# A change to a kernel

A Trainium2 kernel in Tile for eight cores. Each change is traced through the code before it is run; then its result is given, and at the end why.

## The inputs

From the reference program:

~~~python
D_MODEL = 1024
BATCH = 1
SEQ = 256
DEPTH = 1
MLA_HEADS = 8
MLA_Q_LORA = 384
MLA_KV_LORA = 256
MLA_DN = 64
MLA_DR = 32
MLA_DV = 64
ROPE_THETA = 10000.0
Q_BLOCK = 128
SSM_HEADS = 16
SSM_HEAD_DIM = 64
SSM_D_INNER = SSM_HEADS * SSM_HEAD_DIM
SSM_GROUPS = 4
SSM_STATE = 64
SSM_CONV = 5
SSM_CHUNK = 128
SSM_CONV_DIM = SSM_D_INNER + 2 * SSM_GROUPS * SSM_STATE
CNV_CH = 512
CNV_WIDTH = 31
N_EXPERTS = 32
TOP_K = 4
D_FF = 1024
SWIGLU_LIMIT = 7.0
SWIGLU_ALPHA = 1.702
MOE_BLOCK = 128
DN_ALPHA = (2 * DEPTH) ** 0.25
DN_BETA = (8 * DEPTH) ** -0.25
IN_SIZES = (MLA_Q_LORA, MLA_KV_LORA, MLA_DR,
            SSM_D_INNER, SSM_CONV_DIM, 2 * SSM_HEADS,
            CNV_CH, CNV_CH,
            3 * D_MODEL)
N_IN = sum(IN_SIZES)
kernel_name = "hybrid_mla_ssd_conformer_moe_deepnorm"
~~~

The reference program's inputs, by name, type and shape, before any split over the cores:

~~~text
x: bfloat16 [1, 256, 1024]
w_in: bfloat16 [1, 1024, 7360]
b_in: bfloat16 [1, 7360]
mla_q_norm: bfloat16 [1, 384]
mla_kv_norm: bfloat16 [1, 256]
mla_w_uq: bfloat16 [1, 384, 768]
mla_w_ukv: bfloat16 [1, 256, 1024]
w_br_attn: bfloat16 [1, 512, 1024]
ssm_conv_w: bfloat16 [1, 5, 1536]
ssm_conv_b: bfloat16 [1, 1536]
ssm_dt_bias: bfloat16 [1, 2, 16]
ssm_a_log: bfloat16 [1, 2, 16]
ssm_d: bfloat16 [1, 16]
ssm_norm: bfloat16 [1, 1024]
w_br_ssm: bfloat16 [1, 1024, 1024]
cnv_dw_w: bfloat16 [1, 31, 512]
cnv_dw_b: bfloat16 [1, 512]
cnv_ln_g: bfloat16 [1, 512]
cnv_ln_b: bfloat16 [1, 512]
w_br_conv: bfloat16 [1, 512, 1024]
b_br_conv: bfloat16 [1, 1024]
w_out: bfloat16 [1, 1024, 1024]
ln1_g: bfloat16 [1, 1024]
ln1_b: bfloat16 [1, 1024]
router_w: bfloat16 [1, 1024, 32]
router_b: bfloat16 [1, 32]
moe_w_gate_up: bfloat16 [1, 32, 1024, 2048]
moe_b_gate_up: bfloat16 [1, 32, 2048]
moe_w_down: bfloat16 [1, 32, 1024, 1024]
moe_b_down: bfloat16 [1, 32, 1024]
ln2_g: bfloat16 [1, 1024]
ln2_b: bfloat16 [1, 1024]
~~~

## The kernel

This version passes the check below. Parts that the changes do not touch are left out, as marked.

~~~python
import ml_dtypes
import numpy as np
import concourse.bass as bass
from concourse import mybir
BF = mybir.dt.bfloat16
F32 = mybir.dt.float32
H = mybir.dt.float16
I32 = mybir.dt.int32
ALU = mybir.AluOpType
ACT = mybir.ActivationFunctionType
AX = mybir.AxisListType
EIGHT = ("core_a", "core_b", "hbm")
GROUPS = [list(range(8))]
ALPHA = 2.0 ** 0.25
C = 96
def input_shard_spec():
    s = EIGHT
    return {
        "mla_q_norm": (None, s), "mla_kv_norm": (None, s),
        "mla_w_uq": (None, None, s), "mla_w_ukv": (None, None, s),
        "w_br_attn": (None, None, s), "w_br_ssm": (None, None, s), "w_br_conv": (None, None, s),
        "ssm_dt_bias": (None, None, s), "ssm_a_log": (None, None, s), "ssm_d": (None, s), "ssm_norm": (None, s),
        "cnv_dw_w": (None, None, s), "cnv_dw_b": (None, s), "cnv_ln_g": (None, s), "cnv_ln_b": (None, s),
        "b_br_conv": (None, s), "w_out": (None, None, s),
        "moe_w_gate_up": (None, s, None, None), "moe_b_gate_up": (None, s, None),
        "moe_w_down": (None, s, None, None), "moe_b_down": (None, s, None), "ln2_g": (None, s), "ln2_b": (None, s),
    }
def _consts():
    i = np.arange(128)
    cb = np.zeros((128, 896), np.float32)
    cb[:, 0:128] = np.eye(128)
    cb[:, 128:256] = (i[:, None] <= i[None, :])
    cb[:, 256:384] = (i[:, None] >= i[None, :])
    cb[:, 384:512] = (i[:, None] < i[None, :])
    cb[:, 512:640] = i[None, :]
    cb[:, 640:768] = np.where(i[:, None] <= i[None, :], 0.0, -1e30)
    cb[:, 768:896] = np.where(i[:, None] >= i[None, :], 0.0, -1e30)
    cf = np.zeros((128, 128), np.float32)
    pos = (np.arange(256)[:, None] * 10000.0 ** (-np.arange(0, 32, 2) / 32.0)[None, :]).astype(np.float32)
    cos, sin = np.cos(pos), np.sin(pos)
    for t in range(2):
        c, s = cos[t * 128:(t + 1) * 128], sin[t * 128:(t + 1) * 128]
        cf[:, 32 * t:32 * t + 16] = c
        cf[:, 32 * t + 16:32 * t + 32] = c
        cf[:, 64 + 32 * t:64 + 32 * t + 16] = -s
        cf[:, 64 + 32 * t + 16:64 + 32 * t + 32] = s
    return cb.astype(ml_dtypes.bfloat16), cf
def kernel(tc, ins, outs):
    nc = tc.nc
    v, sc, gp, pe, sy = nc.vector, nc.scalar, nc.gpsimd, nc.tensor, nc.sync
    cb_np, cf_np = _consts()
    cb_d, cf_d = nc.inline_tensor(cb_np, name="kconsts_b"), nc.inline_tensor(cf_np, name="kconsts_f")
    pid = sy.partition_id()
# ... lines 54 to 56 left out
    b_in = ins["b_in"]
    def mm(out, l, r, first, last):
        return pe.matmul(out, lhsT=l, rhs=r, start=first, stop=last)
    def gather(out, src):
        with tc.collective(replica_groups=GROUPS, shared_outs=[out[:]], sems=1) as cc:
            (r,) = cc.sems
            inc = cc.remote_dma_broadcast_einops(out[:], src[:], remote_sem=r, repeat="R p f -> S p R f")
            cc.wait_inc(r, inc, acquire=[out[:]])
    def payload(pool, n, name, tag=""):
        snd = pool.tile([128, n], I32, name=name + "s")
        rcv = pool.tile([128, 8, n], I32, name=name + "r", tag=tag or name + "r")
        return snd, rcv
    wp = tc.alloc_tile_pool(name="wp", bufs=2)
    cp = tc.alloc_tile_pool(name="cp", bufs=1)
    pp = tc.alloc_tile_pool(name="pp", bufs=8, space=bass.MemoryType.PSUM)
    def ps(shape, dt=F32, name="ps"):
        return pp.tile(shape, dt, name=name, tag="ps")
    wgu, wdn = {}, {}
    def expert_tiles(e, pool):
        wgu[e] = pool.tile([128, 8, 2048], BF, name=f"wgu{e}", tag="wgu")
        wdn[e] = pool.tile([128, 8, 1024], BF, name=f"wdn{e}", tag="wdn")
    stream = []
    def paced(dst, src):
        d = sy.dma_start(out=dst, in_=src)
        shape = dst.shape
        size, run = 2, 2 * shape[-1]
        for n in shape:
            size *= n
        cost = size / (330e3 if run >= 512 else 180e3)
        k, tot = len(stream) - 1, 0.0
        while k >= 0 and tot < 2.4:
            tot += stream[k][1]
            k -= 1
        if k >= 0:
            tc.add_manual_dep(d.ins, stream[k][0].ins.name,
                              mybir.DependencyInfo(mybir.DependencyClass.Sync, mybir.DependencyReason.DATA),
                              reason="load stream depth")
        stream.append((d, cost))
    def load_gu(e):
        src = ins["moe_w_gate_up"][0, e].rearrange("(k p) n -> p k n", p=128)
        for k in range(8):
            for n in range(2):
                paced(wgu[e][:, k, n * 1024:n * 1024 + 1024], src[:, k, n * 1024:n * 1024 + 1024])
    def load_dn(e):
        src = ins["moe_w_down"][0, e].rearrange("(k p) n -> p k n", p=128)
        for k in range(8):
            paced(wdn[e][:, k, :], src[:, k, :])
    cb = cp.tile([128, 896], BF, name="cb")
    cf = cp.tile([128, 128], F32, name="cf")
    ident = cp.tile([128, 128], F32, name="ident")
    identb, triu, tril, triu_s = (cb[:, 128 * q:128 * q + 128] for q in range(4))
    iota = cb[:, 512:512 + C]
    negu, negl = cb[:, 640:768], cb[:, 768:896]
    onesb = cp.tile([128, 128], BF, name="onesb")
    half = cp.tile([128, 16], F32, name="half")
    lnb = cp.tile([128, 4, 128], F32, name="lnb")
    x1own = cp.tile([128, 2, 128], F32, name="x1own")
    g4w = cp.tile([128, 8, 204], I32, name="g4w")
    g4 = g4w[:].bitcast(BF)
    cst = cp.tile([128, 2, 32], F32, name="cst")
    gbc = cp.tile([128, 16], F32, name="gbc")
    bgu = cp.tile([128, 2048], BF, name="bgu")
    bdn = cp.tile([4, 1024], BF, name="bdn")
    identh = cp.tile([128, 128], H, name="identh")
    pb = tc.alloc_tile_pool(name="pb", bufs=1, side="right")
    p1 = tc.alloc_tile_pool(name="p1", bufs=1)
    def T(shape, dt, name, tag=""):
        return p1.tile(shape, dt, name=name, tag=tag or name)
    def B(shape, dt, name, tag=""):
        return pb.tile(shape, dt, name=name, tag=tag or name)
    sc.preload_act_table_set("natural_log_exp_and_others")
    xsb = T([128, 2, 1024], BF, "xsb", tag="tga")
    xv = ins["x"][0].rearrange("(t p) d -> p t d", p=128)
    sy.dma_start(out=xsb[:, 0, :], in_=xv[:, 0, :])
    sc.dma_start(out=cb[:, 0:128], in_=cb_d[:, 0:128])
    sc.dma_start(out=xsb[:, 1, :], in_=xv[:, 1, :])
    wc = T([128, 8, 96], BF, "wc")
    paced(wc[:, :, 0:48], win[:, :, bass.ds(pid * 48, 48)])
    paced(wc[:, :, 64:96], win[:, :, bass.ds(pid * 32 + 384, 32)])
    vra = T([128, 128], BF, "vra")
    vrb = T([128, 128], BF, "vrb")
    vrc = B([128, 128], BF, "vrc")
    vrd = B([16, 128], BF, "vrd")
    for q in (vra[:], vrb[:], vrc[:]):
        gp.memset(q, 0.0)
    grp_g = pid_g // 2
    grp = pid // 2
    def row(dst, src, eng=None):
        (eng or gp).dma_start(out=dst, in_=src)
    row(vra[0:1, 0:48], b_in[0:1, bass.ds(pid * 48, 48)], sy)
    row(vra[0:1, 64:96], b_in[0:1, bass.ds(pid * 32 + 384, 32)], sy)
    row(vra[1:2, 0:48], ins["mla_q_norm"][0:1, :])
    row(vra[1:2, 64:96], ins["mla_kv_norm"][0:1, :])
    row(vra[2:3, 0:64].rearrange("o (r c) -> o r c", c=32),
        b_in[0:1, 640:5824].rearrange("o (r c) -> o r c", c=2592)[:, :, 0:32])
    row(vra[3:4, 0:4], ins["ssm_dt_bias"][0].rearrange("d h -> (d h)")[None, :])
    row(vra[3:4, 4:8], ins["ssm_a_log"][0].rearrange("d h -> (d h)")[None, :])
    row(vra[3:4, 8:10], ins["ssm_d"][0:1, :])
    sc.dma_start(out=cb[:, 128:896], in_=cb_d[:, 128:896])
# ... lines 156 to 175 left out
    row(vrb[8:9, :].rearrange("o (r c) -> o r c", c=64),
        ins["ssm_conv_b"][0:1, 1024:1536].rearrange("o (r c) -> o r c", c=256)[:, :, bass.ds(grp_g * 64, 64)])
    row(vrb[7:8, :], ins["ssm_conv_b"][0:1, bass.ds(pid_g * 128, 128)])
    wbc = T([128, 8, 128], BF, "wbc", tag="d")
    paced(wbc[:, :, 0:64], win[:, :, bass.ds(grp * 64 + 2720, 64)])
    paced(wbc[:, :, 64:128], win[:, :, bass.ds(grp * 64 + 2976, 64)])
    row(vrb[9:10, :], ins["ssm_norm"][0:1, :], sy)
    row(vrb[10:11, 64:128], ins["cnv_ln_g"][0:1, :], sy)
    row(vrb[11:12, 64:128], ins["cnv_ln_b"][0:1, :], sy)
    row(cf[:], cf_d[:], sy)
    wqk = T([128, 8, 224], BF, "wqk")
    v.memset(wqk[:], 0.0)
    paced(wqk[0:48, :, 0:96], ins["mla_w_uq"][0].rearrange("(r p) f -> p r f", p=48))
    paced(wqk[64:96, :, 96:224], ins["mla_w_ukv"][0].rearrange("(r p) f -> p r f", p=32))
    wz = T([128, 8, 128], BF, "wz", tag="e")
    paced(wz[:], win[:, :, bass.ds(pid * 128 + 672, 128)])
    wg = B([128, 8, 3, 128], BF, "wg", tag="f")
    for j in range(3):
        paced(wg[:, :, j, :], win[:, :, bass.ds(pid * 128 + 4288 + 1024 * j, 128)])
    wb = B([128, 8, 128], BF, "wb")
    paced(wb[0:64], ins["w_br_attn"][0].rearrange("(r p) f -> p r f", p=64))
# ... lines 197 to 201 left out
    xown = B([128, 2, 128], BF, "xown")
    paced(xown[:], xv[:, :, bass.ds(pid * 128, 128)])
    rwv = ins["router_w"][0].rearrange("(r p) e -> p r e", p=128)
    rwb = B([128, 8, 32], BF, "rwb")
    paced(rwb[:], rwv)
    rwo = B([128, 32], BF, "rwo")
    paced(rwo[:], ins["router_w"][0][bass.ds(pid * 128, 128), :])
    row(vrc[3:4, :], ins["b_br_conv"][0:1, :], sy)
    row(vrc[0:3, :], b_in[0:1, 4288:7360].rearrange("o (r c) -> (o r) c", c=1024)[:, bass.ds(pid * 128, 128)], sy)
    row(vrc[4:5, :], ins["ln1_g"][0:1, bass.ds(pid * 128, 128)], sy)
    row(vrc[5:6, :], ins["ln1_b"][0:1, bass.ds(pid * 128, 128)], sy)
    row(vrc[6:7, :], ins["ln2_g"][0:1, :], sy)
    row(vrc[7:8, :], ins["ln2_b"][0:1, :], sy)
    row(vrc[8:9, 0:32], ins["router_b"][0:1, :], sy)
    row(vrd[0:8, :], ins["ln1_g"][0].rearrange("(r p) -> r p", p=128), sy)
    row(vrd[8:16, :], ins["ln1_b"][0].rearrange("(r p) -> r p", p=128), sy)
    v.memset(bgu[:], 0.0)
    for e in range(2):
        expert_tiles(e, wp)
        load_gu(e)
        load_dn(e)
    row(bgu[0:4, :], ins["moe_b_gate_up"][0], sy)
    row(bdn[:], ins["moe_b_down"][0], sy)
    def bcast(out, vr_, r, c0, n, first, last):
        return mm(out, identb[:, r:r + 1].to_broadcast([128, 128]), vr_[:, c0:c0 + n], first, last)
    def colbias(out, vr_, r, c0, m, n, first, last):
        return mm(out, vr_[:, c0:c0 + m], identb[:, r:r + 1].to_broadcast([128, n]), first, last)
    v.memset(onesb[:], 1.0)
    v.memset(half[:], -0.5)
    v.memset(wc[:, :, 48:64], 0.0)
    v.tensor_copy(out=identh[:], in_=identb)
    ii = T([128, 64], BF, "ii")
    v.tensor_copy(out=ii[0:64, :], in_=identb[0:64, 0:64])
    v.tensor_copy(out=ii[64:128, :], in_=identb[64:128, 64:128])
    order1 = tc.manual_schedule(engines={mybir.EngineType.PE})
    order1.__enter__()
    xT = T([128, 8, 256], BF, "xT")
    for h in range(2):
        px = ps([128, 4, 256], BF)
# ... lines 241 to 246 left out
        else:
            sc.copy(out=xT[:, 4:8, :], in_=px[:])
    def proj(w, m=128, last=True):
        o = ps([128, 256])
        for k in range(8):
            mm(o[0:m, :], w(k), xT[:, k, :], k == 0, last and k == 7)
        return o
# ... lines 254 to 262 left out
    sc.activation(out=csq[:], in_=pc[0:96, :], func=ACT.Square, bias=va[0:96, 0:1])
# ... lines 264 to 282 left out
    sc.activation(out=nA[:], in_=dtb[:, 4:8], func=ACT.Exp)
# ... lines 284 to 292 left out
    sc.activation(out=dneg[:], in_=dneg[:], func=ACT.Exp)
    sc.activation(out=dneg[:], in_=dneg[:], func=ACT.Ln, bias=1.0)
# ... lines 295 to 300 left out
    sc.activation(out=ldt[:], in_=dt[:], func=ACT.Ln)
    abc = T([128, 2, 4, 128], H, "abc")
    gp.tensor_copy(out=abc[:].rearrange("p a b c -> p (a b) c"),
                   in_=av[:].rearrange("p a b -> p (a b)").unsqueeze(2).to_broadcast([128, 8, 128]))
    def rstd(dst, src, mul, eps):
        n = dst.shape[1]
        v.tensor_scalar(out=dst, in0=src, scalar1=mul, scalar2=eps, op0=ALU.mult, op1=ALU.add)
        gp.tensor_tensor(out=dst, in0=dst, in1=half[:, 0:n], op=ALU.pow)
    pay1w, g1w = payload(pb, 130, "pay1")
# ... lines 310 to 326 left out
    gp.tensor_scalar(out=vrh[:], in0=vrb[:], scalar1=0.5, scalar2=None, op0=ALU.mult)
    def pre_conv(w, brow, name):
        o = proj(w)
        u = T([128, 260], H, name)
        gp.memset(u[:, 0:2], 0.0)
        gp.memset(u[:, 258:260], 0.0)
        sc.activation(out=u[:, 2:258], in_=o[:], func=ACT.Identity, bias=vc[:, brow:brow + 1])
        return u
    uxs = pre_conv(lambda k: wxs[:, k, :], 1, "uxs")
    ubc = pre_conv(lambda k: wbc[:, k, :], 2, "ubc")
    th = p1.tile([128, 256], F32, name="th", tag="slt", bufs=2)
    sc.activation(out=th[:], in_=pg[:], func=ACT.Tanh, bias=vh[:, 4:5], scale=0.5)
# ... lines 339 to 357 left out
    E = T([128, 2, 2, 384], F32, "E", tag="tga")
# ... lines 359 to 391 left out
    sinb = cf[:, 64:128].rearrange("p (t c) -> p t c", t=2)
    def rope(dst, src, name):
        ra = T([128, 2, 32], F32, "ra" + name)
        rb = T([128, 2, 32], F32, "rb" + name)
        v.tensor_tensor(out=ra[:], in0=src, in1=cosb, op=ALU.mult)
        v.tensor_tensor(out=rb[:, :, 0:16], in0=src[:, :, 16:32], in1=sinb[:, :, 0:16], op=ALU.mult)
        v.tensor_tensor(out=rb[:, :, 16:32], in0=src[:, :, 0:16], in1=sinb[:, :, 16:32], op=ALU.mult)
        v.tensor_tensor(out=dst, in0=ra[:], in1=rb[:], op=ALU.add)
# ... lines 400 to 414 left out
    sc.copy(out=qk[:, 0:2, 0:64], in_=pq[:, :, 0:64])
# ... lines 416 to 424 left out
    sc.activation(out=tbc[:], in_=pbc[:], func=ACT.Tanh)
# ... lines 426 to 431 left out
    txs = p1.tile([128, 256], F32, name="txs", tag="slt", bufs=2)
    sc.activation(out=txs[:], in_=pxs[:], func=ACT.Tanh)
# ... lines 434 to 448 left out
    for t in range(2):
        tt = slice(t, t + 1)
        v.tensor_reduce(out=nmx[:, tt], in_=psc[t][:], axis=AX.X, op=ALU.max, negate=True)
        v.tensor_tensor(out=nmx[:, tt], in0=nmx[:, tt], in1=rq[:, tt], op=ALU.mult)
        sc.activation(out=pr[:, t, :], in_=psc[t][:], func=ACT.Exp, bias=nmx[:, tt], scale=rq[:, tt], accum_out=sm[:, tt])
    pG = ps([128, 2, 256], name="pG")
    for t in range(2):
        mm(pG[:, t, :], bcT[:, 0, t * 128:(t + 1) * 128], bcT[:, 1, :], True, True)
    M = T([128, 2, 2, 256], BF, "M", tag="c")
# ... lines 458 to 460 left out
    for t in range(2):
        pe.transpose(out=pxt[:, t, :], in_=xs[:, t * 128:(t + 1) * 128], identity=identh[:])
    xst = T([128, 2, 128], H, "xst")
    sc.copy(out=xst[:], in_=pxt[:])
    for t in range(2):
        tt = slice(t, t + 1)
        v.reciprocal(out=sm[:, tt], in_=sm[:, tt])
        v.tensor_scalar(out=dgs[:, t, :], in0=identh[:], scalar1=sm[:, tt], scalar2=None, op0=ALU.mult)
        for kt in range(2):
            mm(ppt[:, kt, t * 128:(t + 1) * 128], pr[:, t, kt * 128:(kt + 1) * 128], dgs[:, t, :], True, True)
    pT = T([128, 2, 256], H, "pT")
    v.tensor_copy(out=pT[:, 0, :], in_=ppt[:, 0, :])
    sc.copy(out=pT[:, 1, :], in_=ppt[:, 1, :])
    pz = proj(lambda k: wz[:, k, :], last=False)
    colbias(pz[:], vrb, 0, 0, 128, 256, False, True)
    sz = T([128, 256], F32, "sz")
    tz = p1.tile([128, 256], F32, name="tz", tag="slt", bufs=2)
    sc.activation(out=tz[:], in_=pz[:], func=ACT.Tanh, scale=0.5)
    v.scalar_tensor_tensor(out=sz[:], in0=tz[:], scalar=1.0, in1=pz[:], op0=ALU.add, op1=ALU.mult)
    pY = ps([128, 256], name="pY")
# ... lines 481 to 489 left out
    sc.activation(out=ysq[:], in_=y1[:], func=ACT.Square)
# ... lines 491 to 498 left out
    sc.copy(out=pay1h[0:64, :], in_=pO[:])
# ... lines 500 to 502 left out
    rc = T([128, 2], F32, "rc")
    rstd(rc[:], mv[:, :, 1], 1.0, 1e-5)
    un = T([128, 2, 64], H, "un")
    for t in range(2):
        v.tensor_scalar(out=un[:, t, :], in0=u2[:, t, :], scalar1=mv[:, t, 0:1], scalar2=rc[:, t:t + 1], op0=ALU.subtract, op1=ALU.mult)
    put = ps([128, 2, 128], H)
    for t in range(2):
        pe.transpose(out=put[64:128, t, :], in_=un[:, t, :], identity=identh[:])
    hi = slice(64, 128)
    ct = p1.tile([128, 256], F32, name="ct", tag="slt", bufs=2)
    ch = T([128, 256], F32, "ch")
    putv = put[hi].rearrange("p a b -> p (a b)")
    sc.activation(out=ct[hi], in_=putv, func=ACT.Tanh, scale=vh[hi, 10:11], bias=vh[hi, 11:12])
    v.tensor_scalar(out=ch[hi], in0=putv, scalar1=vh[hi, 10:11], scalar2=vh[hi, 11:12], op0=ALU.mult, op1=ALU.add)
    v.scalar_tensor_tensor(out=pay1h[hi, :], in0=ct[hi], scalar=1.0, in1=ch[hi], op0=ALU.add, op1=ALU.mult)
    gt = B([128, 2, 3, 128], F32, "gt")
    for t in range(2):
        pgt = ps([128, 384])
        for k in range(8):
            mm(pgt[:], xT[:, k, t * 128:(t + 1) * 128], wg[:, k, :, :].rearrange("p a b -> p (a b)"), k == 0, False)
        for j in range(3):
            bcast(pgt[:, 128 * j:128 * j + 128], vrc, j, 0, 128, False, j == 2)
        sc.activation(out=gt[:, t, :, :].rearrange("p a b -> p (a b)"), in_=pgt[:], func=ACT.Tanh, scale=0.5)
    plb = ps([128, 512])
    for j in range(4):
        bcast(plb[:, 128 * j:128 * j + 128], vrc, 4 + j, 0, 128, True, True)
    sc.copy(out=lnb[:].rearrange("p a b -> p (a b)"), in_=plb[:])
    v.tensor_copy(out=ident[:], in_=identb)
    pgb = ps([128, 144], BF)
    pe.transpose(out=pgb[:, 0:16], in_=vrd[:], identity=identb[0:16, 0:16])
    pe.transpose(out=pgb[:, 16:144], in_=vrc[:], identity=identb)
    v.tensor_copy(out=gbc[:], in_=pgb[:, 0:16])
    gown = B([128, 1], F32, "gown")
    v.tensor_copy(out=gown[:], in_=pgb[:, 20:21])
    rwa = B([128, 8, 32], F32, "rwa")
    v.tensor_copy(out=rwa[:], in_=rwb[:])
    gwo = B([128, 32], F32, "gwo")
    v.tensor_scalar(out=gwo[:], in0=rwo[:], scalar1=gown[:], scalar2=None, op0=ALU.mult)
    pcs = ps([128, 2, 32])
    for q in range(2):
        for r in range(8):
            mm(pcs[:, q, :], gbc[:, 8 * q + r:8 * q + r + 1].to_broadcast([128, 128]), rwa[:, r, :], r == 0, q == 0 and r == 7)
    bcast(pcs[:, 1, :], vrc, 8, 0, 32, False, True)
    v.tensor_copy(out=cst[:], in_=pcs[:])
    order1.__exit__(None, None, None)
    p1.release()
    w3 = tc.alloc_tile_pool(name="w3", bufs=1, reuse_waits="tile")
    expert_tiles(2, w3)
    load_gu(2)
    load_dn(2)
    with tc.collective(replica_groups=GROUPS, shared_outs=[g1w[:], g1h[:]], sems=2) as cc:
        r1, r2 = cc.sems
        i1 = cc.remote_dma_broadcast_einops(g1w[:], pay1w[:], remote_sem=r1, repeat="R p f -> S p R f")
        i2 = cc.remote_dma_broadcast_einops(g1h[:], pay1h[:], remote_sem=r2, repeat="R p f -> S p R f")
        cc.wait_inc(r1, i1, acquire=[g1w[:]])
        cc.wait_inc(r2, i2, acquire=[g1h[:]])
    rsum = B([128, 4, 2], F32, "rsum")
    g1s = g1w[:, :, 128:130].bitcast(F32)
    v.tensor_tensor(out=rsum[:], in0=g1s[:, 0:8:2, :], in1=g1s[:, 1:8:2, :], op=ALU.add)
    rs = B([128, 8], F32, "rs")
    rstd(rs[:], rsum[:].rearrange("p a b -> p (a b)"), 1.0 / 256, 4e-6)
    pA = ps([128, 2, 128], name="pA")
    pC = ps([128, 2, 128], name="pC")
    pS = [ps([128, 4, 128], name="pS") for _ in range(2)]
    for t in range(2):
        tt = slice(t * 128, (t + 1) * 128)
        for r in range(8):
            mm(pS[t][:, r // 2, :], g1[:, r, tt], wbs[:, r, :], r % 2 == 0, r % 2 == 1)
    for t in range(2):
        tt = slice(t * 128, (t + 1) * 128)
        for r in range(8):
            mm(pA[:, t, :], g1h[0:64, r, tt], wb[0:64, r, :], r == 0, r == 7)
    for t in range(2):
        tt = slice(t * 128, (t + 1) * 128)
        for r in range(8):
            mm(pC[:, t, :], g1h[64:128, r, tt], wb[64:128, r, :], r == 0, False)
# ... lines 579 to 585 left out
        sc.activation(out=ms1[:, g, :], in_=pS[1][:, g, :], func=ACT.Copy, scale=rs[:, 2 * g + 1:2 * g + 2])
# ... lines 587 to 590 left out
    gp.tensor_tensor(out=mS[:, 1, :], in0=ms1[:, 0, :], in1=ms1[:, 1, :], op=ALU.add)
    v.scalar_tensor_tensor(out=mA[:], in0=gt[:, :, 0, :], scalar=1.0, in1=pA[:], op0=ALU.add, op1=ALU.mult)
    v.scalar_tensor_tensor(out=mC[:], in0=gt[:, :, 2, :], scalar=1.0, in1=pC[:], op0=ALU.add, op1=ALU.mult)
    v.tensor_tensor(out=mA[:], in0=mA[:], in1=mC[:], op=ALU.add)
    v.scalar_tensor_tensor(out=mS[:], in0=gt[:, :, 1, :], scalar=1.0, in1=mS[:], op0=ALU.add, op1=ALU.mult)
    mb = B([128, 2, 128], H, "mb")
    v.tensor_tensor(out=mb[:], in0=mA[:], in1=mS[:], op=ALU.add)
    pmt = ps([128, 256], H)
    for t in range(2):
        pe.transpose(out=pmt[:, t * 128:(t + 1) * 128], in_=mb[:, t, :], identity=identh[:])
    pay2 = B([128, 256], H, "pay2")
    v.tensor_scalar(out=pay2[:], in0=pmt[:], scalar1=0.5, scalar2=None, op0=ALU.mult)
    g2 = B([128, 8, 256], H, "g2", tag="f")
    gather(g2, pay2)
    pm = ps([128, 2, 128], name="pm")
    for t in range(2):
        for r in range(8):
            mm(pm[:, t, :], g2[:, r, t * 128:(t + 1) * 128], wo[:, r, :], r == 0, r == 7)
    rx = x1own
    v.scalar_tensor_tensor(out=rx[:], in0=xown[:], scalar=ALPHA, in1=pm[:], op0=ALU.mult, op1=ALU.add)
    pay4w = pb.tile([128, 204], I32, name="pay4w")
    pxo = ps([128, 256])
    for t in range(2):
        pe.transpose(out=pxo[:, t * 128:(t + 1) * 128], in_=rx[:, t, :], identity=ident[:])
    rT = B([128, 256], F32, "rT")
    sc.copy(out=rT[:], in_=pxo[:])
    gp.tensor_copy(out=pay4w[:, 0:128].bitcast(BF), in_=rx[:].rearrange("p a b -> p (a b)"))
    for t in range(2):
        v.bn_stats(out=pay4w[:, 192 + 6 * t:198 + 6 * t].bitcast(F32), in_=rx[:, t, :])
    plg = ps([128, 2, 32])
    for t in range(2):
        mm(plg[:, t, :], rT[:, t * 128:(t + 1) * 128], gwo[:], True, True)
    v.tensor_copy(out=pay4w[:, 128:192].bitcast(F32), in_=plg[:].rearrange("p a b -> p (a b)"))
    gather(g4w, pay4w)
    pb.release()
    expert_tiles(3, wp)
    load_gu(3)
    load_dn(3)
    p2 = tc.alloc_tile_pool(name="p2", bufs=1, side="right", reuse_waits="tile")
    T = lambda shape, dt, name, tag="": p2.tile(shape, dt, name=name, tag=tag or name)
    def stats(got, tag):
        m = T([128, 2, 2], F32, "lnm" + tag)
        for t in range(2):
            v.bn_aggr(out=m[:, t, :], in_=got[:, :, 6 * t:6 * t + 6])
        s_ = T([128, 2], F32, "lns" + tag)
        rstd(s_[:], m[:, :, 1], 1.0, 1e-5)
        return m, s_
    def affine(r, dst, gi):
        v.tensor_tensor(out=r[:], in0=r[:], in1=lnb[:, gi, :].unsqueeze(1).to_broadcast([128, 2, 128]), op=ALU.mult)
        v.tensor_tensor(out=dst[:], in0=r[:], in1=lnb[:, gi + 1, :].unsqueeze(1).to_broadcast([128, 2, 128]), op=ALU.add)
    mu, s1 = stats(g4w[:, :, 192:204].bitcast(F32), "1")
# ... lines 642 to 652 left out
        sc.activation(out=x1n[:, :, t, :], in_=g4[:, :, t * 128:(t + 1) * 128], func=ACT.Identity, scale=s1[:, t:t + 1], bias=nmu[:, 1, t:t + 1])
# ... lines 654 to 660 left out
    G = T([128, 2, 4], F32, "G")
# ... lines 662 to 667 left out
        sc.activation(out=e4[:, t, :], in_=m8[:, t, 0:4], func=ACT.Exp, bias=nm0[:, t:t + 1], accum_out=se[:, t:t + 1])
# ... lines 669 to 672 left out
        sc.activation(out=G[:, t, :], in_=own[:, t, :], func=ACT.Exp, bias=nm0[:, t:t + 1])
# ... lines 674 to 690 left out
    hb = tc.alloc_tile_pool(name="hb", bufs=2, side="right")
    def gather_tokens(es, r):
        n = len(es)
        S = hb.tile([128, 2, n, C], H, name=f"S{n}", tag="S", bufs=1)
        SG = hb.tile([128, 2, n, C], H, name=f"SG{n}", tag="SG", bufs=1)
        xg = hb.tile([128, 8, n, C], H, name=f"xg{n}", tag="xg", bufs=1)
        for t in range(2):
            for i, e in enumerate(es):
                if r == 0:
                    v.tensor_scalar(out=S[:, t, i], in0=iota, scalar1=pos[:, t, e:e + 1], scalar2=None, op0=ALU.is_equal)
                else:
                    v.tensor_scalar(out=S[:, t, i], in0=iota, scalar1=float(r * C), scalar2=pos[:, t, e:e + 1], op0=ALU.add, op1=ALU.is_equal)
        for k in range(8):
            o = ps([128, n, C], name="oxg")
            for t in range(2):
                mm(o[:].rearrange("p a b -> p (a b)"), x1n[:, k, t, :], S[:, t].rearrange("p a b -> p (a b)"), t == 0, t == 1)
            if k % 2 == 0:
                v.tensor_scalar(out=xg[:, k], in0=o[:], scalar1=gbc[:, k:k + 1], scalar2=gbc[:, 8 + k:9 + k], op0=ALU.mult, op1=ALU.add)
            else:
                sc.activation(out=xg[:, k], in_=o[:], func=ACT.Identity, scale=gbc[:, k:k + 1], bias=gbc[:, 8 + k:9 + k])
        GT = []
        for i, e in enumerate(es):
            for t in range(2):
                v.tensor_scalar(out=SG[:, t, i], in0=S[:, t, i], scalar1=G[:, t, e:e + 1], scalar2=None, op0=ALU.mult)
            g_ = hb.tile([C, 256], H, name=f"GT{n}", bufs=n)
            og = ps([C, 256], H, name="og")
            for t in range(2):
                pe.transpose(out=og[:, t * 128:(t + 1) * 128], in_=SG[:, t, i], identity=identh[:])
            v.tensor_copy(out=g_[:], in_=og[:])
            GT.append(g_)
        return [xg[:, :, i, :] for i in range(n)], GT
    def expert(e, r, xg, wgu_, wdn_):
        yb = hb.tile([C, 1024], BF, name="yb", tag=f"yb{r > 0}", bufs=1 if r else 4)
        h_ = hb.tile([128, 8, C], BF, name="h_")
        for q in range(2):
            pgu = [ps([128, 4, C], name="pgu") for _ in range(2)]
            for i in range(2):
                for j in range(4):
                    c0 = 1024 * i + 128 * (4 * q + j)
                    for k in range(8):
                        mm(pgu[i][:, j, :], wgu_[:, k, c0:c0 + 128], xg[:, k, :], k == 0, False)
                    mm(pgu[i][:, j, :], bgu[:, c0:c0 + 128], identb[:, e:e + 1].to_broadcast([128, C]), False, True)
            g_ = hb.tile([128, 4, C], BF, name="g_")
            u_ = hb.tile([128, 4, C], BF, name="u_")
            t_ = hb.tile([128, 4, C], BF, name="t_")
            v.tensor_scalar(out=g_[:], in0=pgu[0][:], scalar1=7.0, scalar2=0.5, op0=ALU.min, op1=ALU.mult)
            sc.activation(out=t_[:], in_=g_[:], func=ACT.Tanh, scale=1.702)
            v.tensor_scalar(out=u_[:], in0=pgu[1][:], scalar1=7.0, scalar2=-7.0, op0=ALU.min, op1=ALU.max)
            v.scalar_tensor_tensor(out=u_[:], in0=u_[:], scalar=1.0, in1=g_[:], op0=ALU.add, op1=ALU.mult)
            v.scalar_tensor_tensor(out=h_[:, 4 * q:4 * q + 4, :], in0=t_[:], scalar=1.0, in1=u_[:], op0=ALU.add, op1=ALU.mult)
        py = [ps([C, 512], name="py") for _ in range(2)]
        for j in range(8):
            for n in range(2):
                mm(py[n][:], h_[:, j, :], wdn_[:, j, n * 512:(n + 1) * 512], j == 0, j == 7)
        v.tensor_copy(out=yb[:, 0:512], in_=py[0][:])
        sc.copy(out=yb[:, 512:1024], in_=py[1][:])
        return yb
    XG, GTs0 = gather_tokens(range(4), 0)
# ... lines 749 to 752 left out
    v.tensor_copy(out=G4[:], in_=pg4[:])
    ovf = T([128, 2, 1024], BF, "ovf", tag="big1")
    for t in range(2):
        for n in range(2):
            o = ps([128, 512], name="ob")
            mm(o[:], G4[:, t * 128:(t + 1) * 128], bdn[:, n * 512:(n + 1) * 512], True, True)
            if n == 0:
                v.tensor_copy(out=ovf[:, t, n * 512:(n + 1) * 512], in_=o[:])
            else:
                sc.copy(out=ovf[:, t, n * 512:(n + 1) * 512], in_=o[:])
    for t in range(2):
        v.tensor_scalar(out=x1own[:, t, :], in0=x1own[:, t, :], scalar1=mu[:, t, 0:1], scalar2=s1[:, t:t + 1], op0=ALU.subtract, op1=ALU.mult)
    affine(x1own, x1own, 0)
    GTs, ybs = [], []
    for e in range(4):
        xg, GT = XG[e], GTs0[e]
        GTs.append(GT)
        ybs.append(expert(e, 0, xg, wgu[e], wdn[e]))
    with tc.If(most > C):
        for e in range(4):
            expert_tiles(4, w3)
            for k in range(8):
                sy.dma_start(out=wgu[4][:, k, :], in_=ins["moe_w_gate_up"][0, e, k * 128:(k + 1) * 128, :])
                sy.dma_start(out=wdn[4][:, k, :], in_=ins["moe_w_down"][0, e, k * 128:(k + 1) * 128, :])
            for r in range(1, -(-256 // C)):
                (xg,), (GT,) = gather_tokens([e], r)
                yb = expert(e, r, xg, wgu[4], wdn[4])
                for t in range(2):
                    for n in range(2):
                        o = ps([128, 512], name="oo")
                        mm(o[:], GT[:, t * 128:(t + 1) * 128], yb[:, n * 512:(n + 1) * 512], True, True)
                        sl = ovf[:, t, n * 512:(n + 1) * 512]
                        v.tensor_tensor(out=sl, in0=sl, in1=o[:], op=ALU.add)
    pay5 = T([128, 8, 2, 128], BF, "pay5", tag="big0")
    for t in range(2):
        for n in range(2):
            o = ps([128, 512], name="oc")
            tt = slice(t * 128, (t + 1) * 128)
            cc_ = slice(n * 512, (n + 1) * 512)
            mm(o[:], identb, ovf[:, t, cc_], True, False)
            for e in range(4):
                mm(o[:], GTs[e][:, tt], ybs[e][:, cc_], False, e == 3)
            dst = pay5[:, 4 * n:4 * n + 4, t, :]
            ov = o[:].rearrange("p (a b) -> p a b", a=4)
            if n == 0:
                v.tensor_copy(out=dst, in_=ov)
            else:
                sc.copy(out=dst, in_=ov)
    g5 = T([128, 8, 256], BF, "g5")
    with tc.collective(replica_groups=GROUPS, shared_outs=[g5[:]], sems=1) as cc:
        (r_,) = cc.sems
        inc = cc.remote_dma_broadcast_einops(g5[:], pay5[:].rearrange("p a b c -> p a (b c)"), remote_sem=r_, rearrange="R P S F -> S P R F")
        cc.wait_inc(r_, inc, acquire=[g5[:]])
    pr5 = ps([128, 256], name="pr5")
    for r in range(8):
        mm(pr5[:], identb, g5[:, r, :], r == 0, r == 7)
    r2 = T([128, 2, 128], F32, "r2")
    v.scalar_tensor_tensor(out=r2[:], in0=x1own[:], scalar=ALPHA, in1=pr5[:].rearrange("p (a b) -> p a b", a=2), op0=ALU.mult, op1=ALU.add)
    ob = T([128, 2, 128], BF, "ob")
    payn = T([128, 2, 6], F32, "payn")
    for t in range(2):
        v.bn_stats(out=payn[:, t, :], in_=r2[:, t, :])
    gn = T([128, 8, 12], F32, "gn")
    gather(gn, payn[:].rearrange("p a b -> p (a b)"))
    m2, s2 = stats(gn[:], "2")
    for t in range(2):
        v.tensor_scalar(out=r2[:, t, :], in0=r2[:, t, :], scalar1=m2[:, t, 0:1], scalar2=s2[:, t:t + 1], op0=ALU.subtract, op1=ALU.mult)
    affine(r2, ob, 2)
    of = T([128, 8, 2, 128], BF, "of", tag="big1")
    gather(of[:].rearrange("p a b c -> p a (b c)"), ob[:].rearrange("p a b -> p (a b)"))
    ov = outs[0][0].rearrange("(t p) (r c) -> p r t c", p=128, r=8)
    for t in range(2):
        sy.dma_start(out=ov[:, :, t, :], in_=of[:, :, t, :])
    for p in (hb, p2, w3, pp, cp, wp):
        p.release()
~~~

## The check

Each version is built for the chip and then run in the instruction-level simulator with its race detector on. The run must end, and the outputs must be finite and agree with the reference within bounds. A version can fail by a data race, a semaphore race, a deadlock, NaN or inf, wrong values, a read of memory that it has not written, or a refusal by the build. The simulator fills memory that was never written with NaN and refuses most reads of bytes that still belong to an earlier tile. Tile gives a tile its slot at its first write; tiles of one tag take their slots in the order in which the code first writes them, while other ready work may be reordered; a deadlock over slots is found when the kernel is built.

## Change 1, to the kernel above

~~~diff
--- before.py
+++ after.py
@@ -23,7 +23,7 @@
         "cnv_dw_w": (None, None, s), "cnv_dw_b": (None, s), "cnv_ln_g": (None, s), "cnv_ln_b": (None, s),
         "b_br_conv": (None, s), "w_out": (None, None, s),
         "moe_w_gate_up": (None, s, None, None), "moe_b_gate_up": (None, s, None),
-        "moe_w_down": (None, s, None, None), "moe_b_down": (None, s, None), "ln2_g": (None, s), "ln2_b": (None, s),
+        "moe_w_down": (None, s, None, None), "moe_b_down": (None, s, None),
     }
 def _consts():
     i = np.arange(128)
@@ -69,8 +69,13 @@
     wp = tc.alloc_tile_pool(name="wp", bufs=2)
     cp = tc.alloc_tile_pool(name="cp", bufs=1)
     pp = tc.alloc_tile_pool(name="pp", bufs=8, space=bass.MemoryType.PSUM)
-    def ps(shape, dt=F32, name="ps"):
-        return pp.tile(shape, dt, name=name, tag="ps")
+    psum = [pp]
+    def ps(shape, dt=F32, name="ps", tag="ps"):
+        return psum[-1].tile(shape, dt, name=name, tag=tag)
+    def warm(n, l, r):
+        o = ps([128, 512], name="warm")
+        for _ in range(n):
+            mm(o[:], l, r, True, True)
     wgu, wdn = {}, {}
     def expert_tiles(e, pool):
         wgu[e] = pool.tile([128, 8, 2048], BF, name=f"wgu{e}", tag="wgu")
@@ -97,6 +102,8 @@
         for k in range(8):
             for n in range(2):
                 paced(wgu[e][:, k, n * 1024:n * 1024 + 1024], src[:, k, n * 1024:n * 1024 + 1024])
+                if later:
+                    row(*later.pop(0), sy)
     def load_dn(e):
         src = ins["moe_w_down"][0, e].rearrange("(k p) n -> p k n", p=128)
         for k in range(8):
@@ -109,7 +116,8 @@
     negu, negl = cb[:, 640:768], cb[:, 768:896]
     onesb = cp.tile([128, 128], BF, name="onesb")
     half = cp.tile([128, 16], F32, name="half")
-    lnb = cp.tile([128, 4, 128], F32, name="lnb")
+    lnb = cp.tile([128, 2, 128], F32, name="lnb")
+    vrd = cp.tile([32, 128], BF, name="vrd")
     x1own = cp.tile([128, 2, 128], F32, name="x1own")
     g4w = cp.tile([128, 8, 204], I32, name="g4w")
     g4 = g4w[:].bitcast(BF)
@@ -136,7 +144,6 @@
     vra = T([128, 128], BF, "vra")
     vrb = T([128, 128], BF, "vrb")
     vrc = B([128, 128], BF, "vrc")
-    vrd = B([16, 128], BF, "vrd")
     for q in (vra[:], vrb[:], vrc[:]):
         gp.memset(q, 0.0)
     grp_g = pid_g // 2
@@ -189,6 +196,8 @@
     paced(wqk[64:96, :, 96:224], ins["mla_w_ukv"][0].rearrange("(r p) f -> p r f", p=32))
     wz = T([128, 8, 128], BF, "wz", tag="e")
     paced(wz[:], win[:, :, bass.ds(pid * 128 + 672, 128)])
+    row(vrc[0:3, :], b_in[0:1, 4288:7360].rearrange("o (r c) -> (o r) c", c=1024)[:, bass.ds(pid * 128, 128)], sy)
+    row(vrc[3:4, :], ins["b_br_conv"][0:1, :], sy)
     wg = B([128, 8, 3, 128], BF, "wg", tag="f")
     for j in range(3):
         paced(wg[:, :, j, :], win[:, :, bass.ds(pid * 128 + 4288 + 1024 * j, 128)])
@@ -206,24 +215,24 @@
     paced(rwb[:], rwv)
     rwo = B([128, 32], BF, "rwo")
     paced(rwo[:], ins["router_w"][0][bass.ds(pid * 128, 128), :])
-    row(vrc[3:4, :], ins["b_br_conv"][0:1, :], sy)
-    row(vrc[0:3, :], b_in[0:1, 4288:7360].rearrange("o (r c) -> (o r) c", c=1024)[:, bass.ds(pid * 128, 128)], sy)
-    row(vrc[4:5, :], ins["ln1_g"][0:1, bass.ds(pid * 128, 128)], sy)
-    row(vrc[5:6, :], ins["ln1_b"][0:1, bass.ds(pid * 128, 128)], sy)
-    row(vrc[6:7, :], ins["ln2_g"][0:1, :], sy)
-    row(vrc[7:8, :], ins["ln2_b"][0:1, :], sy)
-    row(vrc[8:9, 0:32], ins["router_b"][0:1, :], sy)
-    row(vrd[0:8, :], ins["ln1_g"][0].rearrange("(r p) -> r p", p=128), sy)
-    row(vrd[8:16, :], ins["ln1_b"][0].rearrange("(r p) -> r p", p=128), sy)
+    later = [(vrc[4:5, :], ins["ln1_g"][0:1, bass.ds(pid * 128, 128)]),
+             (vrc[5:6, :], ins["ln1_b"][0:1, bass.ds(pid * 128, 128)]),
+             (vrc[8:9, 0:32], ins["router_b"][0:1, :]),
+             (vrd[0:8, :], ins["ln1_g"][0].rearrange("(r p) -> r p", p=128)),
+             (vrd[8:16, :], ins["ln1_b"][0].rearrange("(r p) -> r p", p=128)),
+             (vrd[16:24, :], ins["ln2_g"][0].rearrange("(r p) -> r p", p=128)),
+             (vrd[24:32, :], ins["ln2_b"][0].rearrange("(r p) -> r p", p=128)),
+             (bgu[0:4, :], ins["moe_b_gate_up"][0]),
+             (bdn[:], ins["moe_b_down"][0])]
     v.memset(bgu[:], 0.0)
     for e in range(2):
         expert_tiles(e, wp)
         load_gu(e)
         load_dn(e)
-    row(bgu[0:4, :], ins["moe_b_gate_up"][0], sy)
-    row(bdn[:], ins["moe_b_down"][0], sy)
     def bcast(out, vr_, r, c0, n, first, last):
         return mm(out, identb[:, r:r + 1].to_broadcast([128, 128]), vr_[:, c0:c0 + n], first, last)
+    def bcast_k(out, vr_, r):
+        return mm(out, identb[0:32, r:r + 1].to_broadcast([32, 128]), vr_[:, :], True, True)
     def colbias(out, vr_, r, c0, m, n, first, last):
         return mm(out, vr_[:, c0:c0 + m], identb[:, r:r + 1].to_broadcast([128, n]), first, last)
     v.memset(onesb[:], 1.0)
@@ -462,6 +471,15 @@
         pe.transpose(out=pxt[:, t, :], in_=xs[:, t * 128:(t + 1) * 128], identity=identh[:])
     xst = T([128, 2, 128], H, "xst")
     sc.copy(out=xst[:], in_=pxt[:])
+    gt = B([128, 2, 3, 128], F32, "gt")
+    def gates(t):
+        pgt = ps([128, 384])
+        for k in range(8):
+            mm(pgt[:], xT[:, k, t * 128:(t + 1) * 128], wg[:, k, :, :].rearrange("p a b -> p (a b)"), k == 0, False)
+        for j in range(3):
+            bcast(pgt[:, 128 * j:128 * j + 128], vrc, j, 0, 128, False, j == 2)
+        sc.activation(out=gt[:, t, :, :].rearrange("p a b -> p (a b)"), in_=pgt[:], func=ACT.Tanh, scale=0.5)
+    gates(0)
     for t in range(2):
         tt = slice(t, t + 1)
         v.reciprocal(out=sm[:, tt], in_=sm[:, tt])
@@ -515,35 +533,7 @@
     sc.activation(out=ct[hi], in_=putv, func=ACT.Tanh, scale=vh[hi, 10:11], bias=vh[hi, 11:12])
     v.tensor_scalar(out=ch[hi], in0=putv, scalar1=vh[hi, 10:11], scalar2=vh[hi, 11:12], op0=ALU.mult, op1=ALU.add)
     v.scalar_tensor_tensor(out=pay1h[hi, :], in0=ct[hi], scalar=1.0, in1=ch[hi], op0=ALU.add, op1=ALU.mult)
-    gt = B([128, 2, 3, 128], F32, "gt")
-    for t in range(2):
-        pgt = ps([128, 384])
-        for k in range(8):
-            mm(pgt[:], xT[:, k, t * 128:(t + 1) * 128], wg[:, k, :, :].rearrange("p a b -> p (a b)"), k == 0, False)
-        for j in range(3):
-            bcast(pgt[:, 128 * j:128 * j + 128], vrc, j, 0, 128, False, j == 2)
-        sc.activation(out=gt[:, t, :, :].rearrange("p a b -> p (a b)"), in_=pgt[:], func=ACT.Tanh, scale=0.5)
-    plb = ps([128, 512])
-    for j in range(4):
-        bcast(plb[:, 128 * j:128 * j + 128], vrc, 4 + j, 0, 128, True, True)
-    sc.copy(out=lnb[:].rearrange("p a b -> p (a b)"), in_=plb[:])
-    v.tensor_copy(out=ident[:], in_=identb)
-    pgb = ps([128, 144], BF)
-    pe.transpose(out=pgb[:, 0:16], in_=vrd[:], identity=identb[0:16, 0:16])
-    pe.transpose(out=pgb[:, 16:144], in_=vrc[:], identity=identb)
-    v.tensor_copy(out=gbc[:], in_=pgb[:, 0:16])
-    gown = B([128, 1], F32, "gown")
-    v.tensor_copy(out=gown[:], in_=pgb[:, 20:21])
-    rwa = B([128, 8, 32], F32, "rwa")
-    v.tensor_copy(out=rwa[:], in_=rwb[:])
-    gwo = B([128, 32], F32, "gwo")
-    v.tensor_scalar(out=gwo[:], in0=rwo[:], scalar1=gown[:], scalar2=None, op0=ALU.mult)
-    pcs = ps([128, 2, 32])
-    for q in range(2):
-        for r in range(8):
-            mm(pcs[:, q, :], gbc[:, 8 * q + r:8 * q + r + 1].to_broadcast([128, 128]), rwa[:, r, :], r == 0, q == 0 and r == 7)
-    bcast(pcs[:, 1, :], vrc, 8, 0, 32, False, True)
-    v.tensor_copy(out=cst[:], in_=pcs[:])
+    gates(1)
     order1.__exit__(None, None, None)
     p1.release()
     w3 = tc.alloc_tile_pool(name="w3", bufs=1, reuse_waits="tile")
@@ -555,12 +545,14 @@
         i1 = cc.remote_dma_broadcast_einops(g1w[:], pay1w[:], remote_sem=r1, repeat="R p f -> S p R f")
         i2 = cc.remote_dma_broadcast_einops(g1h[:], pay1h[:], remote_sem=r2, repeat="R p f -> S p R f")
         cc.wait_inc(r1, i1, acquire=[g1w[:]])
+        rsum = B([128, 4, 2], F32, "rsum")
+        g1s = g1w[:, :, 128:130].bitcast(F32)
+        v.tensor_tensor(out=rsum[:], in0=g1s[:, 0:8:2, :], in1=g1s[:, 1:8:2, :], op=ALU.add)
+        rs = B([128, 8], F32, "rs")
+        rstd(rs[:], rsum[:].rearrange("p a b -> p (a b)"), 1.0 / 256, 4e-6)
         cc.wait_inc(r2, i2, acquire=[g1h[:]])
-    rsum = B([128, 4, 2], F32, "rsum")
-    g1s = g1w[:, :, 128:130].bitcast(F32)
-    v.tensor_tensor(out=rsum[:], in0=g1s[:, 0:8:2, :], in1=g1s[:, 1:8:2, :], op=ALU.add)
-    rs = B([128, 8], F32, "rs")
-    rstd(rs[:], rsum[:].rearrange("p a b -> p (a b)"), 1.0 / 256, 4e-6)
+    order2 = tc.manual_schedule(engines={mybir.EngineType.PE})
+    order2.__enter__()
     pA = ps([128, 2, 128], name="pA")
     pC = ps([128, 2, 128], name="pC")
     pS = [ps([128, 4, 128], name="pS") for _ in range(2)]
@@ -602,6 +594,27 @@
     v.tensor_scalar(out=pay2[:], in0=pmt[:], scalar1=0.5, scalar2=None, op0=ALU.mult)
     g2 = B([128, 8, 256], H, "g2", tag="f")
     gather(g2, pay2)
+    plb = ps([128, 512])
+    for j in range(2):
+        bcast(plb[:, 128 * j:128 * j + 128], vrc, 4 + j, 0, 128, True, True)
+    sc.copy(out=lnb[:].rearrange("p a b -> p (a b)"), in_=plb[:, 0:256])
+    v.tensor_copy(out=ident[:], in_=identb)
+    pgb = ps([128, 144], BF)
+    pe.transpose(out=pgb[:, 0:16], in_=vrd[0:16, :], identity=identb[0:16, 0:16])
+    pe.transpose(out=pgb[:, 16:144], in_=vrc[:], identity=identb)
+    v.tensor_copy(out=gbc[:], in_=pgb[:, 0:16])
+    gown = B([128, 1], F32, "gown")
+    v.tensor_copy(out=gown[:], in_=pgb[:, 20:21])
+    rwa = B([128, 8, 32], F32, "rwa")
+    v.tensor_copy(out=rwa[:], in_=rwb[:])
+    gwo = B([128, 32], F32, "gwo")
+    v.tensor_scalar(out=gwo[:], in0=rwo[:], scalar1=gown[:], scalar2=None, op0=ALU.mult)
+    pcs = ps([128, 2, 32])
+    for q in range(2):
+        for r in range(8):
+            mm(pcs[:, q, :], gbc[:, 8 * q + r:8 * q + r + 1].to_broadcast([128, 128]), rwa[:, r, :], r == 0, q == 0 and r == 7)
+    bcast(pcs[:, 1, :], vrc, 8, 0, 32, False, True)
+    v.tensor_copy(out=cst[:], in_=pcs[:])
     pm = ps([128, 2, 128], name="pm")
     for t in range(2):
         for r in range(8):
@@ -622,6 +635,8 @@
         mm(plg[:, t, :], rT[:, t * 128:(t + 1) * 128], gwo[:], True, True)
     v.tensor_copy(out=pay4w[:, 128:192].bitcast(F32), in_=plg[:].rearrange("p a b -> p (a b)"))
     gather(g4w, pay4w)
+    warm(11, g4[:, 0, 0:128], g4[:, 1:3, 0:256])
+    order2.__exit__(None, None, None)
     pb.release()
     expert_tiles(3, wp)
     load_gu(3)
@@ -692,7 +707,6 @@
     def gather_tokens(es, r):
         n = len(es)
         S = hb.tile([128, 2, n, C], H, name=f"S{n}", tag="S", bufs=1)
-        SG = hb.tile([128, 2, n, C], H, name=f"SG{n}", tag="SG", bufs=1)
         xg = hb.tile([128, 8, n, C], H, name=f"xg{n}", tag="xg", bufs=1)
         for t in range(2):
             for i, e in enumerate(es):
@@ -710,17 +724,18 @@
                 sc.activation(out=xg[:, k], in_=o[:], func=ACT.Identity, scale=gbc[:, k:k + 1], bias=gbc[:, 8 + k:9 + k])
         GT = []
         for i, e in enumerate(es):
+            SG = hb.tile([128, 2, C], H, name="SG")
             for t in range(2):
-                v.tensor_scalar(out=SG[:, t, i], in0=S[:, t, i], scalar1=G[:, t, e:e + 1], scalar2=None, op0=ALU.mult)
+                v.tensor_scalar(out=SG[:, t], in0=S[:, t, i], scalar1=G[:, t, e:e + 1], scalar2=None, op0=ALU.mult)
             g_ = hb.tile([C, 256], H, name=f"GT{n}", bufs=n)
             og = ps([C, 256], H, name="og")
             for t in range(2):
-                pe.transpose(out=og[:, t * 128:(t + 1) * 128], in_=SG[:, t, i], identity=identh[:])
+                pe.transpose(out=og[:, t * 128:(t + 1) * 128], in_=SG[:, t], identity=identh[:])
             v.tensor_copy(out=g_[:], in_=og[:])
             GT.append(g_)
         return [xg[:, :, i, :] for i in range(n)], GT
     def expert(e, r, xg, wgu_, wdn_):
-        yb = hb.tile([C, 1024], BF, name="yb", tag=f"yb{r > 0}", bufs=1 if r else 4)
+        yb = hb.tile([C, 1024], BF, name="yb", tag=f"yb{r > 0}", bufs=1 if r else 3)
         h_ = hb.tile([128, 8, C], BF, name="h_")
         for q in range(2):
             pgu = [ps([128, 4, C], name="pgu") for _ in range(2)]
@@ -763,11 +778,16 @@
     for t in range(2):
         v.tensor_scalar(out=x1own[:, t, :], in0=x1own[:, t, :], scalar1=mu[:, t, 0:1], scalar2=s1[:, t:t + 1], op0=ALU.subtract, op1=ALU.mult)
     affine(x1own, x1own, 0)
-    GTs, ybs = [], []
-    for e in range(4):
-        xg, GT = XG[e], GTs0[e]
-        GTs.append(GT)
-        ybs.append(expert(e, 0, xg, wgu[e], wdn[e]))
+    pp.release()
+    psum.append(tc.alloc_tile_pool(name="pp2", bufs=4, space=bass.MemoryType.PSUM, reuse_waits="tile"))
+    gb2 = T([128, 2, 1024], H, "gb2")
+    for q in range(2):
+        for n in range(2):
+            o = ps([128, 512], name="ogb")
+            for r in range(4):
+                bcast_k(o[:, 128 * r:128 * r + 128], vrd, 16 + 8 * q + 4 * n + r)
+            v.tensor_copy(out=gb2[:, q, 512 * n:512 * n + 512], in_=o[:])
+    ybs = [expert(e, 0, XG[e], wgu[e], wdn[e]) for e in range(3)]
     with tc.If(most > C):
         for e in range(4):
             expert_tiles(4, w3)
@@ -783,21 +803,29 @@
                         mm(o[:], GT[:, t * 128:(t + 1) * 128], yb[:, n * 512:(n + 1) * 512], True, True)
                         sl = ovf[:, t, n * 512:(n + 1) * 512]
                         v.tensor_tensor(out=sl, in0=sl, in1=o[:], op=ALU.add)
+    oc = [[ps([128, 512], name="oc", tag="oc") for n in range(2)] for t in range(2)]
+    def combine(e, first, last):
+        for t in range(2):
+            for n in range(2):
+                if e < 0:
+                    mm(oc[t][n][:], identb, ovf[:, t, n * 512:(n + 1) * 512], first, last)
+                else:
+                    mm(oc[t][n][:], GTs0[e][:, t * 128:(t + 1) * 128], ybs[e][:, n * 512:(n + 1) * 512], first, last)
+    combine(-1, True, False)
+    for e in range(3):
+        combine(e, False, False)
+    ybs.append(expert(3, 0, XG[3], wgu[3], wdn[3]))
+    combine(3, False, True)
     pay5 = T([128, 8, 2, 128], BF, "pay5", tag="big0")
     for t in range(2):
         for n in range(2):
-            o = ps([128, 512], name="oc")
-            tt = slice(t * 128, (t + 1) * 128)
-            cc_ = slice(n * 512, (n + 1) * 512)
-            mm(o[:], identb, ovf[:, t, cc_], True, False)
-            for e in range(4):
-                mm(o[:], GTs[e][:, tt], ybs[e][:, cc_], False, e == 3)
             dst = pay5[:, 4 * n:4 * n + 4, t, :]
-            ov = o[:].rearrange("p (a b) -> p a b", a=4)
+            ov = oc[t][n][:].rearrange("p (a b) -> p a b", a=4)
             if n == 0:
                 v.tensor_copy(out=dst, in_=ov)
             else:
                 sc.copy(out=dst, in_=ov)
+    warm(6, identb, gb2[:, 0, 0:512])
     g5 = T([128, 8, 256], BF, "g5")
     with tc.collective(replica_groups=GROUPS, shared_outs=[g5[:]], sems=1) as cc:
         (r_,) = cc.sems
@@ -808,20 +836,32 @@
         mm(pr5[:], identb, g5[:, r, :], r == 0, r == 7)
     r2 = T([128, 2, 128], F32, "r2")
     v.scalar_tensor_tensor(out=r2[:], in0=x1own[:], scalar=ALPHA, in1=pr5[:].rearrange("p (a b) -> p a b", a=2), op0=ALU.mult, op1=ALU.add)
-    ob = T([128, 2, 128], BF, "ob")
     payn = T([128, 2, 6], F32, "payn")
+    payr = T([128, 2, 128], H, "payr")
     for t in range(2):
         v.bn_stats(out=payn[:, t, :], in_=r2[:, t, :])
+    sc.copy(out=payr[:], in_=r2[:])
     gn = T([128, 8, 12], F32, "gn")
-    gather(gn, payn[:].rearrange("p a b -> p (a b)"))
-    m2, s2 = stats(gn[:], "2")
-    for t in range(2):
-        v.tensor_scalar(out=r2[:, t, :], in0=r2[:, t, :], scalar1=m2[:, t, 0:1], scalar2=s2[:, t:t + 1], op0=ALU.subtract, op1=ALU.mult)
-    affine(r2, ob, 2)
-    of = T([128, 8, 2, 128], BF, "of", tag="big1")
-    gather(of[:].rearrange("p a b c -> p a (b c)"), ob[:].rearrange("p a b -> p (a b)"))
-    ov = outs[0][0].rearrange("(t p) (r c) -> p r t c", p=128, r=8)
-    for t in range(2):
-        sy.dma_start(out=ov[:, :, t, :], in_=of[:, :, t, :])
-    for p in (hb, p2, w3, pp, cp, wp):
+    of = T([128, 8, 2, 128], H, "of", tag="big1")
+    with tc.collective(replica_groups=GROUPS, shared_outs=[gn[:], of[:]], sems=2) as cc:
+        r1_, r2_ = cc.sems
+        i1 = cc.remote_dma_broadcast_einops(gn[:], payn[:].rearrange("p a b -> p (a b)"), remote_sem=r1_, repeat="R p f -> S p R f")
+        i2 = cc.remote_dma_broadcast_einops(of[:].rearrange("p a b c -> p a (b c)"), payr[:].rearrange("p a b -> p (a b)"),
+                                            remote_sem=r2_, repeat="R p f -> S p R f")
+        cc.wait_inc(r1_, i1, acquire=[gn[:]])
+        m2, s2 = stats(gn[:], "2")
+        cc.wait_inc(r2_, i2, acquire=[of[:]])
+    outb = T([128, 2, 1024], BF, "outb", tag="g5")
+    z = T([128, 2, 1024], H, "z", tag="big0")
+    nm2 = T([128, 2], F32, "nm2")
+    v.scalar_tensor_tensor(out=nm2[:], in0=m2[:, :, 0], scalar=-1.0, in1=s2[:], op0=ALU.mult, op1=ALU.mult)
+    ov = outs[0][0].rearrange("(t p) d -> t p d", p=128)
+    zv = [z[:, t, :].rearrange("p (r c) -> p r c", r=8) for t in range(2)]
+    v.tensor_scalar(out=zv[0], in0=of[:, :, 0, :], scalar1=m2[:, 0, 0:1], scalar2=s2[:, 0:1], op0=ALU.subtract, op1=ALU.mult)
+    sc.activation(out=zv[1], in_=of[:, :, 1, :], func=ACT.Identity, scale=s2[:, 1:2], bias=nm2[:, 1:2])
+    for t in range(2):
+        v.tensor_tensor(out=z[:, t, :], in0=z[:, t, :], in1=gb2[:, 0, :], op=ALU.mult)
+        v.tensor_tensor(out=outb[:, t, :], in0=z[:, t, :], in1=gb2[:, 1, :], op=ALU.add)
+        sy.dma_start(out=ov[t], in_=outb[:, t, :])
+    for p in (hb, p2, w3, psum[-1], cp, wp):
         p.release()
~~~

### Trace

1. The hunks in order.
- `input_shard_spec`: `ln2_g`, `ln2_b` no longer sharded.
- `ps` takes a tag and the newest pool in `psum`; `warm` writes one [128,512] PSUM tile n times.
- `load_gu` pops `later` rows onto the sync queue.
- `lnb` shrinks to [128,2,128]; `vrd` moves to `cp` as [32,128].
- `vrc` rows 0-3 load earlier; rows 4, 5, 8, `vrd`, `bgu`, `bdn` load through `later`; `bcast_k` is new.
- `gt` and `gates` move; the lnb/gbc/cst block moves behind `gather(g2, pay2)`.
- `rsum`, `rs` move between two `wait_inc`; `order2` is added on PE; `warm(11, ...)`.
- `SG` becomes per expert; tag `ybFalse` falls to 3 slots.
- `pp` is released; `pp2` has 4 banks per tag; `gb2` is new.
- Experts 0-2 run before `tc.If`, expert 3 after it; `oc` holds four banks.
- The output tail sends `payr` as fp16 with the statistics; `outb` has tag `g5`, `z` tag `big0`.

2. Does `later` finish before its readers? `load_gu(0)` runs 8 × 2 = 16 trips with 9 entries. Trip 1 pops `vrc[4:5]`, trip 5 pops `vrd[8:16]`, trip 9 pops `bdn`; trips 10 to 16 pop nothing. The list is bound before `load_gu(0)` is called, and `v.memset(bgu[:], 0.0)` precedes the `bgu[0:4]` row. All rows of `vrd` are written: 0:8, 8:16, 16:24, 24:32. Its readers come much later in code, so the traced dependency covers them.

3. Do moved indices still match? `pgb[:, 16:144]` is the transpose of `vrc`, so column 20 is row 4, the own slice of `ln1_g`. `lnb` holds rows 4 and 5, and the only remaining call is `affine(x1own, x1own, 0)`, using indices 0 and 1. Rows 6 and 7 of `vrc` stay zero from the memset and nobody reads them as parameters. In `bcast_k`, rows run from 16 + 0 + 0 + 0 = 16 to 16 + 8 + 4 + 3 = 31, block 128 by block 128: `gb2[:,0]` is ln2_g, `gb2[:,1]` is ln2_b. K is 32 on both operands.

4. `gates(0)` reads `vrc` rows 0 to 2 and `wg`, both written earlier in code; `gates(1)` reads the same. `gt` is in `pb` and read after the collective. The accumulation begins with `k == 0` over all 384 columns, one bank of 1536 bytes; the later bcasts add. These values are right.

5. `warm(11, g4[:, 0, 0:128], g4[:, 1:3, 0:256])`: K = 128, M = 128, N = 2 × 256 = 512 fp32, one bank. `g4w` is fully received by the gather, and bf16 columns 0:256 hold the `rx` copy (128 words). Nothing reads the result. Whether the builder minds a 3-D rhs against a 2-D output cannot be told from the printed lines.

6. PSUM pools: `pp` held 8 banks in tag `ps`. `pp2` has `bufs=4`, tags `ps` and `oc`, thus 4 + 4 = 8 banks of 2 KiB, exactly the eight the Trainium skill's PSUM page gives. Is `pp` used after release? Later calls go through `psum[-1]`, and the tiles of `pp` read afterwards are none in the printed code. An expert takes `pgu` twice two slots and then two `py`, which 4 slots serve as older ones are evacuated.

7. Slots of `ybFalse`: yb0, yb1, yb2 fill three. yb3 needs yb0 released, whose last readers are `combine(0, ...)`, written before `expert(3, ...)`. `combine` waits for `ovf`, hence for the If, and then frees yb0. That chain alone closes.

8. What else does moving expert 3 past the If extend? `XG` are four slices of one tile: `return [xg[:, :, i, :] for i in range(n)]`, allocated by
`xg = hb.tile([128, 8, n, C], H, name=f"xg{n}", tag="xg", bufs=1)`.
Its last reader used to be `expert(3, 0, ...)` ahead of `tc.If(most > C)`. It is now `ybs.append(expert(3, 0, XG[3], wgu[3], wdn[3]))`, after the block. Inside the block, the first trip (e = 0, r = 1) calls `gather_tokens([e], r)`, which makes `xg1` with the same tag "xg" and one slot. Its first write, `v.tensor_scalar(out=xg[:, k], ...)` at k = 0, needs that slot, still held by `xg4`.

9. Could expert 3's reads of `xg4` be scheduled ahead of the block, so that `xg4` is released in time? Those reads are the matmuls into `pgu`, tag `ps`. The block's own `ps` tiles (`oxg`, `og`, `pgu`, `py`, `oo`) come earlier in the code, and tiles of one tag are first written in code order, so expert 3's `pgu` cannot be written before the block's. `h_`, `g_`, `u_` and `t_` share their tags with the block likewise. The If is also one discrete unit, so expert 3 cannot be interleaved into it. The cycle: xg1's write waits for release of xg4; that release waits for expert 3's gate-up matmuls; those wait for `pgu` slots behind the block's tiles, hence behind xg1. It does not depend on the value of `most`, since slots are assigned at build.

10. The neighbouring tags do not share this fault. `S` (bufs=1) holds S4, last read by the `SG` multiplies before the block. `GT4` and `GT1` carry different names. `wgu[4]` takes the slot of `wgu[2]` in `w3`, last read by expert 2 before the If; expert 3's weights lie in `wp`.

11. The tail: `outb` is 2 × 1024 × 2 = 4096 bytes, like `g5` (8 × 256 × 2), last read by `pr5`. `z` equals `pay5` in size, and `of` equals `ovf`; their last uses precede in code. `gn` is awaited before `stats`, `of` before `zv`. `nm2` is −mean × rstd, matching the Identity form scale·x + bias. The values look right.

12. The moved `rsum` reads `g1w` after `cc.wait_inc(r1, i1, acquire=[g1w[:]])`, so its data has landed; `rs` is later used by the `pS` evacuation.

13. Weighing: step 9 is a closed cycle on every schedule and is met when the kernel is built; the uncertain 3-D rhs of step 5 is only a possibility. The forecast is a deadlock over the single `xg` slot, between the overflow block and the delayed fourth expert.

Verdict before the run: it deadlocks (chance of passing: 7 in 100).

### Result

The version deadlocked.

~~~text
concourse.bass_interp.DeadlockException: Deadlock detected!
Tile xg1_1745 (needed by I-1725, BassTileConditionalBlock from kernel.py::791) is waiting for a slot of tag 'xg' of pool 'hb' (bufs=1); all of that tag's slots are held by xg4_1043.
If the tiles on a line above must be live at the same time, raise bufs= for their tag or give some of them another tag.
Core 0, ins I-3738, InstMatmult from kernel.py::59 deadlocked waiting for instruction I-3724, InstTensorTensor from kernel.py::805 to complete in instruction I-3738
Core 0, ins I-3739, InstMatmult from kernel.py::59 deadlocked waiting for instruction I-3727, InstTensorTensor from kernel.py::805 to complete in instruction I-3739
Core 0, ins I-3739, InstMatmult from kernel.py::59 deadlocked waiting for instruction I-3738, InstMatmult from kernel.py::59 to start in instruction I-3739
Core 0, ins I-3740, InstMatmult from kernel.py::59 deadlocked waiting for instruction I-3739, InstMatmult from kernel.py::59 to start in instruction I-3740
Core 0, ins I-3743, InstMatmult from kernel.py::59 deadlocked waiting for instruction I-3739, InstMatmult from
~~~

## Trying a fix

Steps 8 and 9 found this: xg1_1745, needed by the conditional block, waits for the one `xg` slot of `hb`, held by xg4_1043 for expert 3. The I-3738 lines follow from the block's unfinished `ovf` adds. xg1 must have room elsewhere; the equally large `h_` slots need no extra bytes.

~~~diff
--- before.py
+++ after.py
@@ -708,5 +708,5 @@
         n = len(es)
         S = hb.tile([128, 2, n, C], H, name=f"S{n}", tag="S", bufs=1)
-        xg = hb.tile([128, 8, n, C], H, name=f"xg{n}", tag="xg", bufs=1)
+        xg = hb.tile([128, 8, n, C], H, name=f"xg{n}", tag="h_" if n == 1 else "xg", bufs=2 if n == 1 else 1)
         for t in range(2):
             for i, e in enumerate(es):
@@ -737,5 +737,5 @@
     def expert(e, r, xg, wgu_, wdn_):
         yb = hb.tile([C, 1024], BF, name="yb", tag=f"yb{r > 0}", bufs=1 if r else 3)
-        h_ = hb.tile([128, 8, C], BF, name="h_")
+        h_ = hb.tile([128, 8, C], BF, name="h_", tag="h_", bufs=2)
         for q in range(2):
             pgu = [ps([128, 4, C], name="pgu") for _ in range(2)]
~~~

The block no longer asks for the slot of xg4. Tag `h_` has two slots of 8 × 96 × 2 = 1536 bytes, and xg1 takes 1536 as well, so the pool does not grow. Inside the block xg1 and `h_` alternate and at most those two must be live together; experts 0 to 2 have released theirs by then, and expert 3 comes later. The remaining risk is a second fault in the new collectives or output tail that the deadlock hid. Chance of passing: 85 in 100.

The patched version passed the check.

The patch cures the fault for the check: expert 3 stays behind the block, and the build and the simulator accept it, though the patched version was not run on a chip. It gives up no part of the change, only some room inside the block, where `xg1` now takes turns with `h_` in two slots. The second edit, which spells out tag and count of `h_`, was not tested alone. No result shows whether the block's body ran.

## Why change 1 failed

A slot is free only after the last read of its tile, and a conditional block is scheduled as one unit. So a tile that is read after the block, by reads that cannot be scheduled ahead of it, must not hold a single slot that the block needs, whichever way the condition falls. Before the change all four experts stood ahead of `with tc.If(most > C):`, and the last read of `xg4` came before the block.

On a chip. The build stops while the instructions are being ordered, so no program exists and nothing reaches a chip.

The trace in hindsight. The forecast was right, and steps 8 and 9 decided it: step 8 found the shared slot, step 9 closed the cycle. Step 6's count also holds: an expert takes 6 `ps` tiles in 4 slots, which works because earlier ones are evacuated. One detail is false: step 4 says that `gates(0)` reads `vrc` rows 0 to 2, but `bcast` passes `vr_[:, c0:c0 + n]`, all 128 rows, and only selects one of them through `identb`. So `gates(0)` also depends on rows 4, 5 and 8 from `later`; these are written earlier in the code too, so the step's conclusion stands. The patched version keeps the 3-D rhs of step 5 and the eight banks of step 6, so those doubts are settled for build and simulator.

To carry over. When a consumer is moved behind a conditional block, check every tag that the block allocates: the tiles whose last reads now follow the block, and cannot be scheduled ahead of it, must leave it the slots of that tag that it needs. With one slot, no tile whose last read cannot be scheduled ahead of the block may hold it.
